# A change to a kernel

A Trainium2 kernel in Tile for eight cores. Each change is traced through the code before it is run; then its result is given, and at the end why.

## The inputs

From the reference program:

~~~python
D_MODEL = 1024
BATCH = 1
SEQ = 1024
DEPTH = 1
GRID_W = 64
Q_BLOCK = 128
ROPE_THETA = 10000.0
EPS = 1e-6
H_A = 8
QK_NOPE = 64
QK_ROPE = 32
V_DIM_A = 64
Q_LORA = 256
KV_LORA = 128
H_B = 8
KV_B = 2
HD_B = 64
D_FF = 4 * D_MODEL
PLE_DIM = 256
IN_SPLITS = [Q_LORA, KV_LORA + QK_ROPE, H_B * HD_B, KV_B * HD_B, KV_B * HD_B, D_MODEL, D_MODEL]
D_IN = sum(IN_SPLITS)
kernel_name = "hybrid_mla_axial_gqa_gated_block"
_drawn_inputs = setup_float32
def setup_float32(seed: int = 0) -> dict:
    key = jax.random.key(0)
    ks = jax.random.split(key, 24)
    f32 = jnp.float32
    def w(k, shape, fan_in):
        return jax.random.normal(k, shape, f32) * (fan_in ** -0.5)
    def gain(k, shape):
        return 1.0 + 0.05 * jax.random.normal(k, shape, f32)
    L = DEPTH
    return {
        "x": jax.random.normal(ks[0], (BATCH, SEQ, D_MODEL), f32),
        "p": jax.random.normal(ks[1], (DEPTH, BATCH, SEQ, PLE_DIM), f32),
        "g_mix": gain(ks[2], (L, D_MODEL)),
        "w_in": w(ks[3], (L, D_MODEL, D_IN), D_MODEL),
        "g_qa": gain(ks[4], (L, Q_LORA)),
        "w_qb": w(ks[5], (L, Q_LORA, H_A * (QK_NOPE + QK_ROPE)), Q_LORA),
        "g_kva": gain(ks[6], (L, KV_LORA)),
        "w_kvb": w(ks[7], (L, KV_LORA, H_A * (QK_NOPE + V_DIM_A)), KV_LORA),
        "g_qn": gain(ks[8], (L, HD_B)),
        "g_kn": gain(ks[9], (L, HD_B)),
        "w_oa": w(ks[10], (L, H_A * V_DIM_A, D_MODEL), H_A * V_DIM_A),
        "w_ob": w(ks[11], (L, H_B * HD_B, D_MODEL), H_B * HD_B),
        "w_o": w(ks[12], (L, D_MODEL, D_MODEL), D_MODEL),
        "g_mlp": gain(ks[13], (L, D_MODEL)),
        "w_up": w(ks[14], (L, D_MODEL, D_FF), D_MODEL),
        "w_down": w(ks[15], (L, D_FF, D_MODEL), D_FF),
        "g_ple": gain(ks[16], (L, D_MODEL)),
        "w_ple_gate": w(ks[17], (L, D_MODEL, D_MODEL), D_MODEL),
        "w_ple": w(ks[18], (L, PLE_DIM, D_MODEL), PLE_DIM),
        "g_final": gain(ks[19], (D_MODEL,)),
    }
def setup_float32(seed=0):
    import zlib
    import numpy as np
    out = dict(_drawn_inputs(seed))
    spreads = {}
    factors = {'g_mix': 8.0,
     'g_qa': 8.0,
     'g_kva': 8.0,
     'g_qn': 8.0,
     'g_kn': 8.0,
     'g_ple': 200.0,
     'g_mlp': 5.852,
     'p': 3.418,
     'w_ple_gate': 4.874,
     'w_ple': 3.408}
    for name, (base, spread) in spreads.items():
        noise = np.random.default_rng([zlib.crc32(name.encode()), seed]).standard_normal(out[name].shape)
        drawn = base * np.exp(spread * noise) if base else spread * noise
        out[name] = __import__('jax').numpy.asarray(drawn.astype(out[name].dtype))
    for name, factor in factors.items():
        out[name] = (out[name] * factor).astype(out[name].dtype)
    return out
def setup_inputs():
    return {k: jnp.asarray(v).astype(jnp.bfloat16) for k, v in setup_float32(0).items()}
~~~

## The kernel

This version passes the check below. Parts that the changes do not touch are left out, as marked.

~~~python
import numpy as np
import concourse.bass as bass
import concourse.tile as tile
from concourse import mybir
from concourse.libnrt import (
    PhysicalAddress,
    get_dma_mask_from_physical,
    logical_to_physical_core_id,
)
P = 128
S = 1024
D = 1024
NT = 8
F32 = mybir.dt.float32
F16 = mybir.dt.float16
BF16 = mybir.dt.bfloat16
ALU = mybir.AluOpType
ACTF = mybir.ActivationFunctionType
AX = mybir.AxisListType
EPS = 1e-6
SCALE_A = 96.0 ** -0.5
SCALE_B = 64.0 ** -0.5
GROUPS = [list(range(8))]
AXES = ("core_a", "core_b", "hbm")
def input_shard_spec():
    return {
        "x": (None, AXES, None),
        "p": (None, None, AXES, None),
        "w_up": (None, None, "hbm"),
        "w_down": (None, "hbm", None),
    }
# ... lines 32 to 35 left out
    def cs(pos):
        a = pos.astype(np.float32)[:, None] * inv[None, :]
        return np.cos(a), np.sin(a)
    c1, s1 = cs(t)
    cr, sr = cs(t // 64)
    cc, sc = cs(t % 64)
# ... lines 42 to 45 left out
def kernel(tc, ins, outs):
# ... lines 47 to 52 left out
    id16_d = nc.inline_tensor(np.eye(P, dtype=np.float16), name="id16")
    pid = nc.sync.partition_id()
    from contextlib import ExitStack
    with ExitStack() as es:
        E = mybir.EngineType
        es.enter_context(tc.manual_schedule(engines={E.PE, E.Activation, E.DVE, E.SP, E.Pool}))
        const = es.enter_context(tc.sbuf_pool(name="const", bufs=1))
        act = es.enter_context(tc.sbuf_pool(name="act", bufs=1))
        wk = es.enter_context(tc.sbuf_pool(name="wk", bufs=2))
# ... lines 62 to 64 left out
        ps = attn_es.enter_context(tc.psum_pool(name="ps", bufs=2))
        def big():
            return ps.tile([P, 1024], F32, name="big", tag="big")
        def mm(name="mm"):
            return ps.tile([P, 512], F32, name=name, tag="mm")
        def tp(dt=F16):
            return ps.tile([P, 1024], dt, name="tp", tag="tp", bufs=1)
        def ops():
            return ps.tile([P, 512], F32, name="o", tag="o", bufs=1)
        x_sb = act.tile([P, D], BF16, name="x_sb")
        nc.scalar.dma_start(out=x_sb[:], in_=x_in[:, :])
        def bcast(name, src, n, eng):
            t = const.tile([P, n], BF16, name=name)
            eng.dma_start(out=t[:], in_=src.partition_broadcast(P))
            return t
        g_mix = bcast("g_mix", ins["g_mix"][0], D, nc.scalar)
        id16 = const.tile([P, P], F16, name="id16s")
        nc.scalar.dma_start(out=id16[:], in_=id16_d[:, :])
        warm = const.tile([P, 512], BF16, name="warm")
        nc.vector.memset(warm[:], 0.0)
        warm2 = const.tile([P, 1], F32, name="warm2")
        nc.scalar.activation(warm2[:], warm[:, 0:1], ACTF.Exp)
        tab = const.tile([P, 192], F32, name="tab")
        nc.sync.dma_start(out=tab[:], in_=tab_d[bass.ds(pid * P, P), :])
        def w_cols(src, lo, n):
            t = ring.tile([P, 8, n], BF16, name="w", tag="w")
            nc.sync.dma_start(
                out=t[:], in_=src[:, lo : lo + n].rearrange("(k p) n -> p k n", p=P)
            )
            return t
        def w_rows(src, lo, nk):
            t = ring.tile([P, nk, D], BF16, name="w", tag="w")
            nc.sync.dma_start(
                out=t[:],
                in_=src[lo * P : (lo + nk) * P, :].rearrange("(k p) n -> p k n", p=P),
            )
            return t
        w_kv = ring.tile([P, 8, 416], BF16, name="w", tag="w")
        w_in_r = w_in.rearrange("(k p) n -> p k n", p=P)
        nc.sync.dma_start(out=w_kv[:, :, 0:160], in_=w_in_r[:, :, 256:416])
        nc.sync.dma_start(out=w_kv[:, :, 160:416], in_=w_in_r[:, :, 928:1184])
        g_kn = bcast("g_kn", ins["g_kn"][0], 64, nc.sync)
        g_kva = bcast("g_kva", ins["g_kva"][0], 128, nc.sync)
        w_kvb = const.tile([P, 1024], BF16, name="w_kvb")
        nc.sync.dma_start(out=w_kvb[:], in_=ins["w_kvb"][0])
        w_qB = w_cols(w_in, 416, 512)
        g_qn = bcast("g_qn", ins["g_qn"][0], 64, nc.sync)
        w_ql = w_cols(w_in, 0, 256)
        g_qa = bcast("g_qa", ins["g_qa"][0], 256, nc.sync)
        w_qb = const.tile([P, 2, 768], BF16, name="w_qb")
        nc.sync.dma_start(
            out=w_qb[:], in_=ins["w_qb"][0].rearrange("(k p) n -> p k n", p=P)
        )
        mhalf = const.tile([P, 8], F32, name="mhalf")
        nc.gpsimd.memset(mhalf[:], -0.5)
        kvt = attn.tile([P, 4, P], F16, name="kvt")
        nc.gpsimd.memset(kvt[:, 1, :], 0.0)
        nc.gpsimd.memset(kvt[:, 1, 0:1], 1.0)
        nc.gpsimd.memset(kvt[:, 1, 96:97], 1.0)
        nc.gpsimd.memset(kvt[:, 2:4, 64:128], 0.0)
        nc.gpsimd.memset(kvt[:, 2:4, 64:65], 1.0)
        payB = attn.tile([P, 386], F16, name="payB")
        nc.gpsimd.memset(payB[:, 320:321], 1.0)
        nc.gpsimd.memset(payB[:, 385:386], 1.0)
        payK = attn.tile([P, 8, P], F16, name="payK")
        payV = attn.tile([P, 8, 65], F16, name="payV")
        nc.gpsimd.memset(payV[:, :, 64:65], 1.0)
        idb = const.tile([P, P], BF16, name="idb")
        h2P = act.tile([P, 8, P], BF16, name="h2P")
        f_in = act.tile([P, D], BF16, name="f_in")
        qtA = attn.tile([P, 8, P], F16, name="qtA")
        nc.gpsimd.memset(qtA[:], 0.0)
        qtB = attn.tile([P, 8, P], F16, name="qtB")
# ... lines 138 to 142 left out
        def fold(g, sc, name):
            cg = const.tile([P, 64], F32, name=name + "c")
            sg = const.tile([P, 64], F32, name=name + "s")
# ... lines 146 to 157 left out
        def rsqrt(ss, n, k=1, name="r"):
            ms = wk.tile([P, k], F32, name="ms", tag="ms%d" % k)
            nc.vector.tensor_scalar(
                ms[:], ss, 1.0 / n, EPS, op0=ALU.mult, op1=ALU.add
            )
            r = act.tile([P, k], F32, name=name)
            nc.gpsimd.tensor_tensor(r[:], ms[:], mhalf[:, :k], ALU.pow)
            return r
        gat = act.tile([P, 2, 8, 512], BF16, name="gat")
        nc.vector.memset(gat[:], 0.0)
        ss0 = act.tile([P, 1], F32, name="ss0")
        h = attn.tile([P, D], F16, name="h")
        nc.scalar.activation(h[:], x_sb[:], ACTF.Square, accum_out=ss0[:])
        r0 = rsqrt(ss0[:], D, name="r0")
        nc.vector.scalar_tensor_tensor(
            h[:], x_sb[:], r0[:], g_mix[:], op0=ALU.mult, op1=ALU.mult
        )
        def transpose_halves(src, dst, dt, ident):
            for hh in range(2):
                pt = (
                    ps.tile([P, 512], dt, name="o", tag="o", bufs=1)
                    if hh else ps.tile([P, 512], dt, name="tp", tag="tp", bufs=1)
                )
                for k in range(4):
                    c = (4 * hh + k) * P
                    nc.tensor.transpose(pt[:, k * P : (k + 1) * P], src[:, c : c + P], ident[:])
                ptv = pt[:].rearrange("p (k t) -> p k t", k=4)
                if hh:
                    nc.scalar.copy(dst[:, 4:8, :], ptv)
                else:
                    nc.vector.tensor_copy(dst[:, 0:4, :], ptv)
        def keep_warm(n):
            wp = big()
            for _ in range(n):
                nc.tensor.matmul(wp[:, 0:512], warm[:, 0:P], warm[:], start=True, stop=True)
        keep_warm(13)
        hT = attn.tile([P, 8, P], F16, name="hT")
        transpose_halves(h, hT, F16, id16)
        cgk, sgk = fold(g_kn, 1.0, "fk")
        tabq = const.tile([P, 64], F32, name="tabq")
        nc.vector.tensor_scalar_mul(tabq[:], tab[:, 0:64], SCALE_A)
        def proj(dst, hTt, w, n, lo=0, kk=8, k0=0, start=True, stop=True):
            for k in range(kk):
                nc.tensor.matmul(
                    dst, hTt[:, k0 + k, :], w[:, k, lo : lo + n],
                    start=start and k == 0, stop=stop and k == kk - 1,
                )
        zx = mm("zx")
        zy = mm("zy")
        zq = ps.tile([P, 512], F32, name="o", tag="o", bufs=1)
        zqB = big()
        for k in range(8):
            nc.tensor.matmul(zx[:, 0:160], hT[:, k, :], w_kv[:, k, 128:288], start=k == 0, stop=k == 7)
# ... lines 211 to 217 left out
        sq = wk.tile([P, 512], BF16, name="sq", tag="sq")
        ssc = act.tile([P, 3], F32, name="ssc")
# ... lines 220 to 231 left out
        rc = act.tile([P, 3], F32, name="rc")
        nc.gpsimd.tensor_scalar_add(rc[:], ssc[:], EPS)
        nc.gpsimd.tensor_tensor(rc[:], rc[:], mhalf[:, 0:3], ALU.pow)
        w_kk = const.tile([P, 512], BF16, name="w_kk")
# ... lines 236 to 239 left out
        t1 = wk.tile([P, 128], F32, name="t1k", tag="t1k")
        t2 = wk.tile([P, 128], F32, name="t2k", tag="t2k")
        t3 = wk.tile([P, 32], F32, name="t3", tag="t3")
        t4 = wk.tile([P, 32], F32, name="t4", tag="t4")
# ... lines 244 to 257 left out
        for t in range(2):
            nc.vector.tensor_tensor(
                t4[:, 16 * t : 16 * t + 16], zpe[:, 16 - 16 * t : 32 - 16 * t],
                s1[:, 16 * t : 16 * t + 16], ALU.mult,
            )
        nc.vector.tensor_add(t1[:], t1[:], t2[:])
# ... lines 264 to 269 left out
        nc.vector.scalar_tensor_tensor(
            kvt[:, 0, :], zy[:, 0:128], rc[:, 0:1], g_kva[:], op0=ALU.mult, op1=ALU.mult
        )
        ptk = ps.tile([P, 512], F16, name="mm", tag="mm")
        for i in (1, 2, 3):
            nc.tensor.transpose(ptk[:, i * P : (i + 1) * P], kvt[:, i, :], id16[:])
        ptc = tp()
        nc.tensor.transpose(ptc[:, 0:P], kvt[:, 0, :], id16[:])
        nc.vector.tensor_copy(payB[:, 0:256], ptk[:, 256:512])
        ckT = attn.tile([P, P], F16, name="ckT")
        nc.vector.tensor_copy(ckT[:], ptc[:, 0:P])
        everyB = attn.tile([P, 8, 386], F16, name="everyB")
        kA = [attn.tile([P, 8, 4, P], F16, name="kA%d" % i) for i in range(2)]
        vA = attn.tile([P, 8, 8, 65], F16, name="vA")
        def after(d, inst):
            tc.add_manual_dep(
                d.ins, inst.ins.name,
                mybir.DependencyInfo(mybir.DependencyClass.Sync, mybir.DependencyReason.DATA),
                reason="exchange first",
            )
        cc = es.enter_context(tc.collective(
            replica_groups=GROUPS,
            shared_outs=[everyB[:], kA[0][:], vA[:], kA[1][:], h2P[:], f_in[:], gat[:]],
            sems=10,
        ))
        cc.remote_dma_broadcast_einops(
            everyB[:], payB[:], remote_sem=cc.sems[0], repeat="R p f -> S p R f"
        )
        proj(zqB[:, 0:512], hT, w_qB, 512)
        sq3 = wk.tile([P, 512], F32, name="sq3", tag="pr", bufs=3)
        pKv = payK[:].rearrange("p (e o) t -> p e o t", o=2)
        for o in range(2):
            lo = 64 - 64 * o
            nc.scalar.copy(
                pKv[lo : lo + 64, :, o, :],
                ptk[lo : lo + 64, P : 2 * P].unsqueeze(1).to_broadcast([64, 4, P]),
            )
        nc.scalar.activation(sq3[:], zqB[:, 0:512], ACTF.Square, scale=0.125)
        cgq, sgq = fold(g_qn, SCALE_B, "fq")
        ssB = act.tile([P, 8], F32, name="ssB")
        nc.vector.tensor_reduce(
            ssB[:], sq3[:].rearrange("p (h d) -> p h d", h=8), axis=AX.X, op=ALU.add
        )
        rB = act.tile([P, 8], F32, name="rB")
        nc.gpsimd.tensor_scalar_add(rB[:], ssB[:], EPS)
        nc.gpsimd.tensor_tensor(rB[:], rB[:], mhalf[:, 0:8], ALU.pow)
        b1 = wk.tile([P, 512], F32, name="b1", tag="pr", bufs=3)
        b2 = wk.tile([P, 512], F32, name="b2", tag="pr", bufs=3)
# ... lines 318 to 346 left out
        for i, (dst, src) in enumerate((
            (kA[0][:].rearrange("p r h t -> p r (h t)"), payK[:, 0:4, :].rearrange("p h t -> p (h t)")),
            (vA[:].rearrange("p r h t -> p r (h t)"), payV[:].rearrange("p h t -> p (h t)")),
            (kA[1][:].rearrange("p r h t -> p r (h t)"), payK[:, 4:8, :].rearrange("p h t -> p (h t)")),
        )):
# ... lines 352 to 356 left out
        ssq = act.tile([P, 1], F32, name="ssq")
        sq2 = wk.tile([P, 512], BF16, name="sq", tag="sq")
# ... lines 359 to 361 left out
        rq = act.tile([P, 1], F32, name="rq")
# ... lines 363 to 374 left out
        cq = attn.tile([P, 256], F16, name="cq")
# ... lines 376 to 378 left out
        qTB = attn.tile([P, 8, P], F16, name="qTB")
        nc.vector.tensor_copy(qTB[:], ptB[:].rearrange("p (k t) -> p k t", k=8))
        nc.gpsimd.tensor_copy(idb[:], id16[:])
        for sem, t in zip(cc.sems[0:4], (everyB, kA[0], vA, kA[1])):
            cc.wait_inc(sem, 16, acquire=[t[:]])
        w_g = []
        for j in range(4):
            t = ring.tile([P, 8, 512], BF16, name="w", tag="w")
# ... lines 387 to 393 left out
        p_sb = act.tile([P, 256], BF16, name="p_sb")
        nc.sync.dma_start(out=p_sb[:], in_=p_in[:, :])
        w_ple = const.tile([P, 2, D], BF16, name="w_ple")
# ... lines 397 to 403 left out
        g_ple = bcast("g_ple", ins["g_ple"][0], D, nc.sync)
        g_fin = bcast("g_fin", ins["g_final"][:], D, nc.sync)
        tq1 = wk.tile([P, 8, 32], F32, name="tq1", tag="tq1")
        tq2 = wk.tile([P, 8, 32], F32, name="tq2", tag="tq2")
        qTA = attn.tile([P, 8, P], F16, name="qTA")
        qa = []
        def latent_proj():
            ptq = tp()
            for k in range(2):
                nc.tensor.transpose(ptq[:, k * P : (k + 1) * P], cq[:, k * P : (k + 1) * P], id16[:])
            cqT = attn.tile([P, 2, P], F16, name="cqT")
            nc.scalar.copy(cqT[:], ptq[:, 0:256].rearrange("p (k t) -> p k t", k=2))
            for hh in range(2):
                t = mm("qa")
                proj(t[:, 0:384], cqT, w_qb, 384, lo=384 * hh, kk=2)
                qa.append(t)
        def latent_q(b):
            qav = qa[b][:, 0:384].rearrange("p (h d) -> p h d", h=4)
            qtv = qtA[:, 4 * b : 4 * b + 4, :].rearrange("p (e o) d -> p e o d", o=2)
            zr = qav[:, :, 64:96]
            nc.vector.tensor_tensor(
                tq1[:, 4 * b : 4 * b + 4, :], zr,
                tabq[:, 0:32].unsqueeze(1).to_broadcast([P, 4, 32]), ALU.mult,
            )
            for t in range(2):
                nc.vector.tensor_tensor(
                    tq2[:, 4 * b : 4 * b + 4, 16 * t : 16 * t + 16],
                    zr[:, :, 16 - 16 * t : 32 - 16 * t],
                    tabq[:, 32 + 16 * t : 48 + 16 * t].unsqueeze(1).to_broadcast([P, 4, 16]),
                    ALU.mult,
                )
            for o in range(2):
                src = qav.rearrange("p (e o) d -> p e o d", o=2)[:, :, o, 0:64]
                nc.scalar.activation(
                    qtv[:, :, o, 64 * o : 64 * o + 64], src, ACTF.Copy, scale=SCALE_A
                )
                nc.gpsimd.tensor_add(
                    qtv[:, :, o, 64 - 32 * o : 96 - 32 * o],
                    tq1[:, 4 * b : 4 * b + 4, :].rearrange("p (e o) d -> p e o d", o=2)[:, :, o, :],
                    tq2[:, 4 * b : 4 * b + 4, :].rearrange("p (e o) d -> p e o d", o=2)[:, :, o, :],
                )
        def latent_qT():
            pt = tp()
            for k in range(8):
                nc.tensor.transpose(pt[:, k * P : (k + 1) * P], qtA[:, k, :], id16[:])
            nc.scalar.copy(qTA[:], pt[:].rearrange("p (k t) -> p k t", k=8))
        tg = act.tile([P, 2048], F16, name="tg")
        def gate(j):
            zg = mm("zg")
            proj(zg[:], hT, w_g[j], 512)
            sl = slice(512 * j, 512 * j + 512)
            nc.scalar.activation(tg[:, sl], zg[:], ACTF.Tanh, scale=0.5)
            nc.gpsimd.tensor_scalar(tg[:, sl], tg[:, sl], 0.5, 0.5, op0=ALU.mult, op1=ALU.add)
        pw = act.tile([P, D], F32, name="pw")
        NH = 16
# ... lines 459 to 461 left out
        qT = [qTB[:, h_, :] for h_ in range(8)] + [qTA[:, h_, :] for h_ in range(8)]
        def keys(i, lo, n):
            if i < 8:
                c = P * (i // 4)
                return everyB[:, lo : lo + n, c : c + P] if n > 1 else everyB[:, lo, c : c + P]
            hd = i - 8
            t = kA[hd // 4]
            return t[:, lo : lo + n, hd % 4, :] if n > 1 else t[:, lo, hd % 4, :]
        def vals(i, k):
            if i < 8:
                c = 256 + 65 * (i // 4)
                return everyB[:, k, c : c + 65]
            return vA[:, k, i - 8, :]
        q2s, prs = {}, {}
        o_cur = [None]
        oT = act.tile([P, 8, P], F16, name="oT")
        def scores(i):
            s_ = big()
            for hh in range(2):
                nc.tensor.matmul(
                    s_[:, 512 * hh : 512 * hh + 512], qT[i], keys(i, 4 * hh, 4),
                    start=True, stop=True,
                )
            t, hd, col = qtok[i]
            nc.vector.tensor_reduce(
                t[:, hd, col : col + 1], s_[:], axis=AX.X, op=ALU.max, negate=True
            )
        def shifted_q(i):
            t, hd, col = qtok[i]
            pt = tp()
            nc.tensor.transpose(pt[:, 0:P], t[:, hd, :], id16[:])
            q2 = wk.tile([P, P], F16, name="q2", tag="q2", bufs=3)
            nc.vector.tensor_copy(q2[:], pt[:, 0:P])
            q2s[i] = q2
        def probs(i):
            q2 = q2s.pop(i)
            pr = wk.tile([P, 8, P], F16, name="pr", tag="pr", bufs=3)
            for half in range(2):
                st = mm("st")
                for k in range(4):
                    nc.tensor.matmul(
                        st[:, P * k : P * k + P], keys(i, 4 * half + k, 1), q2[:],
                        start=True, stop=True,
                    )
                nc.scalar.activation(
                    pr[:, 4 * half : 4 * half + 4, :],
                    st[:].rearrange("p (k t) -> p k t", k=4), ACTF.Exp,
                )
            prs[i] = pr
        def values(i):
            pr = prs.pop(i)
            if i % 4 == 0:
                o_cur[0] = ops()
            o_ps = o_cur[0]
            c = 65 * (i % 4)
            for k in range(8):
                nc.tensor.matmul(
                    o_ps[:, c : c + 65], pr[:, k, :], vals(i, k), start=k == 0, stop=k == 7
                )
            if i % 4 == 3:
                grp = i // 4
                ov = o_ps[:, 0:260].rearrange("p (h d) -> p h d", h=4)
                rl = act.tile([P, 4], F32, name="rl%d" % grp)
                nc.vector.reciprocal(rl[:].unsqueeze(2), ov[:, :, 64:65])
                o_sb = act.tile([P, 256], F16, name="o_sb%d" % grp)
                nc.vector.tensor_tensor(
                    o_sb[:].rearrange("p (h d) -> p h d", h=4), ov[:, :, 0:64],
                    rl[:].unsqueeze(2).to_broadcast([P, 4, 64]), ALU.mult,
                )
                done.append((grp, o_sb))
        def flush():
            while done:
                grp, o_sb = done.pop(0)
                pt = tp()
                for k in range(2):
                    nc.tensor.transpose(
                        pt[:, k * P : (k + 1) * P], o_sb[:, k * P : (k + 1) * P], id16[:]
                    )
                nc.scalar.copy(
                    oT[:, 2 * grp : 2 * grp + 2, :],
                    pt[:, 0:256].rearrange("p (k t) -> p k t", k=2),
                )
        done = []
        fill = {
            0: latent_proj, 1: lambda: (latent_q(0), latent_q(1)), 3: latent_qT,
            8: lambda: gate(0), 16: lambda: gate(1), 17: lambda: gate(2), 18: lambda: gate(3),
        }
        for i in range(NH + 3):
            if i < NH:
                scores(i)
            if 0 <= i - 1 < NH:
                shifted_q(i - 1)
            if 0 <= i - 2 < NH:
                probs(i - 2)
            if i == NH:
                flush()
            if 0 <= i - 3 < NH:
                values(i - 3)
            if i in fill:
                fill[i]()
        flush()
        attn_es.close()
        late = es.enter_context(tc.sbuf_pool(name="late", bufs=1, reuse_waits="tile"))
        psl = es.enter_context(tc.psum_pool(name="psl", bufs=6, reuse_waits="tile"))
        def bank(name="bank"):
            return psl.tile([P, 512], F32, name=name, tag="bank")
        def transpose_half(src, dst, hh, dt, ident):
            pt = psl.tile([P, 512], dt, name="tpl", tag="tpl", bufs=2)
            for k in range(4):
                c = (4 * hh + k) * P
                nc.tensor.transpose(pt[:, k * P : (k + 1) * P], src[:, c : c + P], ident[:])
            ptv = pt[:].rearrange("p (k t) -> p k t", k=4)
            if hh:
                nc.scalar.copy(dst[:, 4:8, :], ptv)
            else:
                nc.vector.tensor_copy(dst[:, 0:4, :], ptv)
        def embed():
            ptp = psl.tile([P, 512], BF16, name="tpl", tag="tpl", bufs=2)
            for k in range(2):
                nc.tensor.transpose(ptp[:, k * P : (k + 1) * P], p_sb[:, k * P : (k + 1) * P], idb[:])
            pT = act.tile([P, 2, P], BF16, name="pT")
            nc.scalar.copy(pT[:], ptp[:, 0:256].rearrange("p (k t) -> p k t", k=2))
            for hh in range(2):
                pp = bank("pp")
                proj(pp[:], pT, w_ple, 512, lo=512 * hh, kk=2)
                nc.scalar.activation(pw[:, 512 * hh : 512 * hh + 512], pp[:], ACTF.Copy, scale=0.5)
        m1 = late.tile([P, D], F16, name="m1")
        m2 = late.tile([P, D], F16, name="m2")
        mg = late.tile([P, D], F16, name="mg")
        mgT = late.tile([P, 8, P], F16, name="mgT")
        for hh in range(2):
            sl = slice(512 * hh, 512 * hh + 512)
            yb = bank("yb")
            proj(yb[:], oT, w_ob, 512, lo=512 * hh, kk=4)
            nc.vector.tensor_tensor(m2[:, sl], yb[:], tg[:, 1024 + 512 * hh : 1536 + 512 * hh], ALU.mult)
        for hh in range(2):
            sl = slice(512 * hh, 512 * hh + 512)
            ya = bank("ya")
            for k in range(4):
                nc.tensor.matmul(
                    ya[:], oT[:, 4 + k, :], w_oa[:, k, sl], start=k == 0, stop=k == 3
                )
            nc.vector.tensor_tensor(m1[:, sl], ya[:], tg[:, sl], ALU.mult)
            nc.vector.tensor_tensor(mg[:, sl], m1[:, sl], m2[:, sl], ALU.add)
        transpose_half(mg, mgT, 0, F16, id16)
        transpose_half(mg, mgT, 1, F16, id16)
        def residual(acc, base, scale, g, name, post=1.0):
            x1 = late.tile([P, D], F32, name="x_" + name, tag="x_" + name)
            ssn = act.tile([P, 2], F32, name="ss_" + name)
            hn = late.tile([P, D], BF16, name="h_" + name)
            hnT = late.tile([P, 8, P], BF16, name="hT_" + name)
            def square(hh):
                sl = slice(512 * hh, 512 * hh + 512)
                jk = wk.tile([P, 512], BF16, name="sq", tag="sq")
                nc.scalar.activation(
                    jk[:], x1[:, sl], ACTF.Square, scale=1.0 / 32, accum_out=ssn[:, hh : hh + 1]
                )
            for hh in range(2):
                sl = slice(512 * hh, 512 * hh + 512)
                if scale is None:
                    nc.vector.tensor_tensor(x1[:, sl], acc[hh][:], base[:, sl], ALU.add)
                else:
                    nc.vector.scalar_tensor_tensor(
                        x1[:, sl], acc[hh][:], scale, base[:, sl], op0=ALU.mult, op1=ALU.add
                    )
                nc.vector.scalar_tensor_tensor(
                    hn[:, sl], x1[:, sl], post, g[:, sl], op0=ALU.mult, op1=ALU.mult
                )
                if hh == 0:
                    transpose_half(hn, hnT, 0, BF16, idb)
                    square(0)
            ms = act.tile([P, 1], F32, name="ms_" + name)
            def finish():
                transpose_half(hn, hnT, 1, BF16, idb)
                square(1)
                nc.gpsimd.tensor_tensor(ms[:], ssn[:, 0:1], ssn[:, 1:2], ALU.add)
                nc.gpsimd.tensor_scalar_add(ms[:], ms[:], EPS)
            return x1, hnT, ms, finish
        xo = [bank("xo") for _ in range(2)]
        for j in range(2):
            for hh in range(2):
                proj(
                    xo[hh][:], mgT, w_o[j], 512, lo=512 * hh,
                    kk=4, k0=4 * j, start=j == 0, stop=j == 1,
                )
        embed()
        x1, h2T, ms1, finish_h2T = residual(xo, x_sb, None, g_mlp, "1")
        def to_sibling(dst, src, sem):
            for arm in tc.SwitchCoreId([E.Pool], n=128):
                there = logical_to_physical_core_id(arm.logical ^ 1)
                pa = PhysicalAddress.from_phys(there)
                cc.remote_dma(
                    dst[:], src[:], remote_sem=sem, pid=pa.pnc, routing_id=pa.rid,
                    dma_engine_mask=get_dma_mask_from_physical(arm.pa.phys, there),
                )
            cc.wait_inc(sem, 16, acquire=[dst[:]])
        w_u = [w_cols(ins["w_up"][0], 512 * c, 512) for c in range(4)]
        r2 = act.tile([P, 1], F32, name="r2")
        uT = [late.tile([P, 16, P], BF16, name="uT%d" % i) for i in range(2)]
        def up_part(up, c, hT_, ks):
            for f in range(4):
                for k in ks:
                    nc.tensor.matmul(
                        up[:, f * P : (f + 1) * P], w_u[c][:, k, f * P : (f + 1) * P],
                        hT_[:, k, :], start=k == 0, stop=k == 7,
                    )
        def up_out(up, c, dst):
            rl = wk.tile([P, 512], F32, name="rl", tag="pr", bufs=3)
            nc.scalar.activation(rl[:], up[:], ACTF.Relu)
            nc.vector.tensor_tensor(
                dst[:, 4 * c : 4 * c + 4, :], rl[:].rearrange("p (f t) -> p f t", f=4),
                rl[:].rearrange("p (f t) -> p f t", f=4), ALU.mult,
            )
        up4 = [bank("up") for _ in range(4)]
        for f in range(4):
            for k in range(4):
                nc.tensor.matmul(
                    up4[f][:, 0:P], w_u[0][:, k, f * P : (f + 1) * P], h2T[:, k, :],
                    start=k == 0, stop=False,
                )
        finish_h2T()
        to_sibling(h2P, h2T, cc.sems[4])
        w_d = []
        for c in range(4):
            t = ring.tile([P, 4, D], BF16, name="w", tag="w")
            d = nc.sync.dma_start(
                out=t[:],
                in_=ins["w_down"][0][512 * c : 512 * c + 512, :].rearrange("(k p) n -> p k n", p=P),
            )
            w_d.append(t)
            if c == 0:
                w_d0 = d
        wpg = [w_cols(ins["w_ple_gate"][0], 512 * hh, 512) for hh in range(2)]
        for f in range(4):
# ... lines 696 to 700 left out
            rl = wk.tile([P, 512], F32, name="rl", tag="pr", bufs=3)
# ... lines 702 to 710 left out
        for c in range(4):
            up = bank("up")
            up_part(up, c, h2P, range(8))
            up_out(up, c, uT[1])
        def down_proj(src):
            f_ = [bank("f") for _ in range(2)]
            for hh in range(2):
                for c in range(4):
                    proj(
                        f_[hh][:], src, w_d[c], 512, lo=512 * hh,
                        kk=4, k0=4 * c, start=c == 0, stop=c == 3,
                    )
            return f_
        fp = down_proj(uT[1])
        part = late.tile([P, D], BF16, name="part")
        nc.vector.tensor_copy(part[:, 0:512], fp[0][:])
        nc.scalar.copy(part[:, 512:1024], fp[1][:])
        to_sibling(f_in, part, cc.sems[5])
        f_ps = down_proj(uT[0])
        for hh in range(2):
            sl = slice(512 * hh, 512 * hh + 512)
            nc.vector.scalar_tensor_tensor(
                x1[:, sl], f_in[:, sl], r2[:], x1[:, sl], op0=ALU.mult, op1=ALU.add
            )
        x2, h3T, ms2, finish_h3T = residual(f_ps, x1, r2[:], g_ple, "2", post=0.5)
        chunks = ((0, 512), (512, 256), (768, 256))
        x2p = late.tile([P, D], F32, name="x2p")
        nc.gpsimd.tensor_tensor(x2p[:, 0:512], x2[:, 0:512], pw[:, 0:512], ALU.add)
        zp = [bank("zp") for _ in chunks]
        def gate_part(i, ks):
            lo, n = chunks[i]
            for k in ks:
                nc.tensor.matmul(
                    zp[i][:, 0:n], h3T[:, k, :],
                    wpg[lo // 512][:, k, lo % 512 : lo % 512 + n], start=k == 0, stop=k == 7,
                )
        for i in range(3):
            gate_part(i, range(4))
        finish_h3T()
        r3h = act.tile([P, 1], F32, name="r3h")
        nc.gpsimd.tensor_tensor(r3h[:], ms2[:], mhalf[:, 0:1], ALU.pow)
        nc.gpsimd.tensor_tensor(x2p[:, 512:1024], x2[:, 512:1024], pw[:, 512:1024], ALU.add)
        x3 = late.tile([P, D], F32, name="x3", tag="x_1")
        x3g = late.tile([P, D], F32, name="x3g")
        ss3 = act.tile([P, 3], F32, name="ss3")
        for i, (lo, n) in enumerate(chunks):
            gate_part(i, range(4, 8))
            sl = slice(lo, lo + n)
            th = wk.tile([P, 512], F32, name="th", tag="pr", bufs=3)
            nc.scalar.activation(th[:, 0:n], zp[i][:, 0:n], ACTF.Tanh, scale=r3h[:])
            nc.vector.tensor_tensor(th[:, 0:n], th[:, 0:n], pw[:, sl], ALU.mult)
            nc.vector.tensor_tensor(x3[:, sl], th[:, 0:n], x2p[:, sl], ALU.add)
            jk = wk.tile([P, 512], BF16, name="sq", tag="sq")
            nc.scalar.activation(
                jk[:, 0:n], x3[:, sl], ACTF.Square, scale=1.0 / 32, accum_out=ss3[:, i : i + 1]
            )
            if i == 0:
                nc.gpsimd.tensor_tensor(x3g[:, sl], x3[:, sl], g_fin[:, sl], ALU.mult)
        nc.vector.tensor_tensor(x3g[:, 512:1024], x3[:, 512:1024], g_fin[:, 512:1024], ALU.mult)
        r3 = act.tile([P, 1], F32, name="r3")
        nc.vector.scalar_tensor_tensor(
            r3[:], ss3[:, 0:1], EPS, ss3[:, 1:2], op0=ALU.add, op1=ALU.add
        )
        nc.vector.tensor_add(r3[:], r3[:], ss3[:, 2:3])
        nc.gpsimd.tensor_tensor(r3[:], r3[:], mhalf[:, 0:1], ALU.pow)
        fin = late.tile([P, D], BF16, name="fin")
        nc.vector.tensor_scalar_mul(fin[:, 0:512], x3g[:, 0:512], r3[:])
        nc.scalar.activation(fin[:, 512:768], x3g[:, 512:768], ACTF.Copy, scale=r3[:])
        nc.vector.tensor_scalar_mul(fin[:, 768:1024], x3g[:, 768:1024], r3[:])
        total = [0, 0]
        for arm in tc.SwitchCoreId([E.Pool], n=128):
            me = arm.logical % 8
            here = arm.pa
            there = logical_to_physical_core_id(arm.logical - me)
            pa = PhysicalAddress.from_phys(there)
            counts = [
                bin(get_dma_mask_from_physical(
                    logical_to_physical_core_id(arm.logical - me + r), there
                )).count("1")
                for r in range(8)
            ]
            sums = [sum(counts[0:4]), sum(counts[4:8])]
            assert total in ([0, 0], sums)
            total = sums
            for hh in range(2):
                sl = slice(512 * hh, 512 * hh + 512)
                cc.remote_dma(
                    gat[:, hh, me, :], fin[:, sl], remote_sem=cc.sems[6 + 2 * hh + me // 4],
                    pid=pa.pnc, routing_id=pa.rid,
                    dma_engine_mask=get_dma_mask_from_physical(here.phys, there),
                )
            if me:
                for hh in range(2):
                    for g in range(2):
                        for _ in range(total[g] // 16):
                            cc.remote_sem_update(
                                cc.sems[6 + 2 * hh + g], pid=here.pnc, routing_id=here.rid,
                                dma_engine_mask=get_dma_mask_from_physical(here.phys, here.phys),
                            )
        ov = out[0].rearrange("(r p) (h f) -> p h r f", r=8, h=2)
        for hh in range(2):
            for g in range(2):
                cc.wait_inc(
                    cc.sems[6 + 2 * hh + g], total[g], acquire=[gat[:, hh, 4 * g : 4 * g + 4, :]]
                )
                nc.sync.dma_start(
                    out=ov[:, hh, 4 * g : 4 * g + 4, :], in_=gat[:, hh, 4 * g : 4 * g + 4, :]
                )
~~~

## The check

Each version is built for the chip and then run in the instruction-level simulator with its race detector on. The run must end, and the outputs must be finite and agree with the reference within bounds. A version can fail by a data race, a semaphore race, a deadlock, NaN or inf, wrong values, a read of memory that it has not written, or a refusal by the build. The simulator fills memory that was never written with NaN and refuses most reads of bytes that still belong to an earlier tile. Tile gives a tile its slot at its first write; tiles of one tag take their slots in the order in which the code first writes them, while other ready work may be reordered; a deadlock over slots is found when the kernel is built.

## Change 1, to the kernel above

~~~diff
--- before.py
+++ after.py
@@ -111,10 +111,6 @@
         g_qn = bcast("g_qn", ins["g_qn"][0], 64, nc.sync)
         w_ql = w_cols(w_in, 0, 256)
         g_qa = bcast("g_qa", ins["g_qa"][0], 256, nc.sync)
-        w_qb = const.tile([P, 2, 768], BF16, name="w_qb")
-        nc.sync.dma_start(
-            out=w_qb[:], in_=ins["w_qb"][0].rearrange("(k p) n -> p k n", p=P)
-        )
         mhalf = const.tile([P, 8], F32, name="mhalf")
         nc.gpsimd.memset(mhalf[:], -0.5)
         kvt = attn.tile([P, 4, P], F16, name="kvt")
@@ -186,8 +182,8 @@
                     nc.scalar.copy(dst[:, 4:8, :], ptv)
                 else:
                     nc.vector.tensor_copy(dst[:, 0:4, :], ptv)
-        def keep_warm(n):
-            wp = big()
+        def keep_warm(n, other=False):
+            wp = ps.tile([P, 512], F32, name="o", tag="o", bufs=1) if other else big()
             for _ in range(n):
                 nc.tensor.matmul(wp[:, 0:512], warm[:, 0:P], warm[:], start=True, stop=True)
         keep_warm(13)
@@ -275,26 +271,30 @@
             nc.tensor.transpose(ptk[:, i * P : (i + 1) * P], kvt[:, i, :], id16[:])
         ptc = tp()
         nc.tensor.transpose(ptc[:, 0:P], kvt[:, 0, :], id16[:])
-        nc.vector.tensor_copy(payB[:, 0:256], ptk[:, 256:512])
+        pay_done = nc.vector.tensor_copy(payB[:, 0:256], ptk[:, 256:512])
         ckT = attn.tile([P, P], F16, name="ckT")
         nc.vector.tensor_copy(ckT[:], ptc[:, 0:P])
         everyB = attn.tile([P, 8, 386], F16, name="everyB")
         kA = [attn.tile([P, 8, 4, P], F16, name="kA%d" % i) for i in range(2)]
         vA = attn.tile([P, 8, 8, 65], F16, name="vA")
+        cc = es.enter_context(tc.collective(
+            replica_groups=GROUPS,
+            shared_outs=[everyB[:], kA[0][:], vA[:], kA[1][:], h2P[:], f_in[:], gat[:]],
+            sems=11,
+        ))
+        cc.remote_dma_broadcast_einops(
+            everyB[:], payB[:], remote_sem=cc.sems[0], repeat="R p f -> S p R f"
+        )
         def after(d, inst):
             tc.add_manual_dep(
                 d.ins, inst.ins.name,
                 mybir.DependencyInfo(mybir.DependencyClass.Sync, mybir.DependencyReason.DATA),
                 reason="exchange first",
             )
-        cc = es.enter_context(tc.collective(
-            replica_groups=GROUPS,
-            shared_outs=[everyB[:], kA[0][:], vA[:], kA[1][:], h2P[:], f_in[:], gat[:]],
-            sems=10,
-        ))
-        cc.remote_dma_broadcast_einops(
-            everyB[:], payB[:], remote_sem=cc.sems[0], repeat="R p f -> S p R f"
-        )
+        w_qb = const.tile([P, 2, 768], BF16, name="w_qb")
+        after(nc.sync.dma_start(
+            out=w_qb[:], in_=ins["w_qb"][0].rearrange("(k p) n -> p k n", p=P)
+        ), pay_done)
         proj(zqB[:, 0:512], hT, w_qB, 512)
         sq3 = wk.tile([P, 512], F32, name="sq3", tag="pr", bufs=3)
         pKv = payK[:].rearrange("p (e o) t -> p e o t", o=2)
@@ -530,21 +530,24 @@
                 )
                 done.append((grp, o_sb))
         def flush():
-            while done:
-                grp, o_sb = done.pop(0)
-                pt = tp()
+            pt = tp()
+            lo = 2 * done[0][0]
+            n = 2 * len(done)
+            for m, (grp, o_sb) in enumerate(done):
                 for k in range(2):
-                    nc.tensor.transpose(
-                        pt[:, k * P : (k + 1) * P], o_sb[:, k * P : (k + 1) * P], id16[:]
-                    )
-                nc.scalar.copy(
-                    oT[:, 2 * grp : 2 * grp + 2, :],
-                    pt[:, 0:256].rearrange("p (k t) -> p k t", k=2),
-                )
+                    c = (2 * m + k) * P
+                    nc.tensor.transpose(pt[:, c : c + P], o_sb[:, k * P : (k + 1) * P], id16[:])
+            nc.vector.tensor_copy(
+                oT[:, lo : lo + n, :], pt[:, 0 : n * P].rearrange("p (k t) -> p k t", k=n)
+            )
+            done.clear()
         done = []
         fill = {
-            0: latent_proj, 1: lambda: (latent_q(0), latent_q(1)), 3: latent_qT,
-            8: lambda: gate(0), 16: lambda: gate(1), 17: lambda: gate(2), 18: lambda: gate(3),
+            0: lambda: keep_warm(3, True),
+            1: lambda: (latent_proj(), keep_warm(3, True), latent_q(0), latent_q(1)),
+            4: latent_qT,
+            8: lambda: gate(0), 15: lambda: gate(1),
+            16: lambda: (flush(), gate(2)), 17: lambda: gate(3),
         }
         for i in range(NH + 3):
             if i < NH:
@@ -553,8 +556,6 @@
                 shifted_q(i - 1)
             if 0 <= i - 2 < NH:
                 probs(i - 2)
-            if i == NH:
-                flush()
             if 0 <= i - 3 < NH:
                 values(i - 3)
             if i in fill:
@@ -572,19 +573,18 @@
                 nc.tensor.transpose(pt[:, k * P : (k + 1) * P], src[:, c : c + P], ident[:])
             ptv = pt[:].rearrange("p (k t) -> p k t", k=4)
             if hh:
-                nc.scalar.copy(dst[:, 4:8, :], ptv)
+                nc.vector.tensor_copy(dst[:, 4:8, :], ptv)
             else:
-                nc.vector.tensor_copy(dst[:, 0:4, :], ptv)
-        def embed():
-            ptp = psl.tile([P, 512], BF16, name="tpl", tag="tpl", bufs=2)
-            for k in range(2):
-                nc.tensor.transpose(ptp[:, k * P : (k + 1) * P], p_sb[:, k * P : (k + 1) * P], idb[:])
-            pT = act.tile([P, 2, P], BF16, name="pT")
-            nc.scalar.copy(pT[:], ptp[:, 0:256].rearrange("p (k t) -> p k t", k=2))
-            for hh in range(2):
-                pp = bank("pp")
-                proj(pp[:], pT, w_ple, 512, lo=512 * hh, kk=2)
-                nc.scalar.activation(pw[:, 512 * hh : 512 * hh + 512], pp[:], ACTF.Copy, scale=0.5)
+                nc.scalar.copy(dst[:, 0:4, :], ptv)
+        ptp = psl.tile([P, 512], BF16, name="tpl", tag="tpl", bufs=2)
+        for k in range(2):
+            nc.tensor.transpose(ptp[:, k * P : (k + 1) * P], p_sb[:, k * P : (k + 1) * P], idb[:])
+        pT = act.tile([P, 2, P], BF16, name="pT")
+        nc.scalar.copy(pT[:], ptp[:, 0:256].rearrange("p (k t) -> p k t", k=2))
+        def embed(hh):
+            pp = bank("pp")
+            proj(pp[:], pT, w_ple, 512, lo=512 * hh, kk=2)
+            nc.scalar.activation(pw[:, 512 * hh : 512 * hh + 512], pp[:], ACTF.Copy, scale=0.5)
         m1 = late.tile([P, D], F16, name="m1")
         m2 = late.tile([P, D], F16, name="m2")
         mg = late.tile([P, D], F16, name="mg")
@@ -631,9 +631,9 @@
                     transpose_half(hn, hnT, 0, BF16, idb)
                     square(0)
             ms = act.tile([P, 1], F32, name="ms_" + name)
+            square(1)
             def finish():
                 transpose_half(hn, hnT, 1, BF16, idb)
-                square(1)
                 nc.gpsimd.tensor_tensor(ms[:], ssn[:, 0:1], ssn[:, 1:2], ALU.add)
                 nc.gpsimd.tensor_scalar_add(ms[:], ms[:], EPS)
             return x1, hnT, ms, finish
@@ -644,7 +644,7 @@
                     xo[hh][:], mgT, w_o[j], 512, lo=512 * hh,
                     kk=4, k0=4 * j, start=j == 0, stop=j == 1,
                 )
-        embed()
+        embed(0)
         x1, h2T, ms1, finish_h2T = residual(xo, x_sb, None, g_mlp, "1")
         def to_sibling(dst, src, sem):
             for arm in tc.SwitchCoreId([E.Pool], n=128):
@@ -672,6 +672,7 @@
                 dst[:, 4 * c : 4 * c + 4, :], rl[:].rearrange("p (f t) -> p f t", f=4),
                 rl[:].rearrange("p (f t) -> p f t", f=4), ALU.mult,
             )
+        embed(1)
         up4 = [bank("up") for _ in range(4)]
         for f in range(4):
             for k in range(4):
@@ -726,63 +727,11 @@
         nc.vector.tensor_copy(part[:, 0:512], fp[0][:])
         nc.scalar.copy(part[:, 512:1024], fp[1][:])
         to_sibling(f_in, part, cc.sems[5])
-        f_ps = down_proj(uT[0])
-        for hh in range(2):
-            sl = slice(512 * hh, 512 * hh + 512)
-            nc.vector.scalar_tensor_tensor(
-                x1[:, sl], f_in[:, sl], r2[:], x1[:, sl], op0=ALU.mult, op1=ALU.add
-            )
-        x2, h3T, ms2, finish_h3T = residual(f_ps, x1, r2[:], g_ple, "2", post=0.5)
-        chunks = ((0, 512), (512, 256), (768, 256))
-        x2p = late.tile([P, D], F32, name="x2p")
-        nc.gpsimd.tensor_tensor(x2p[:, 0:512], x2[:, 0:512], pw[:, 0:512], ALU.add)
-        zp = [bank("zp") for _ in chunks]
-        def gate_part(i, ks):
-            lo, n = chunks[i]
-            for k in ks:
-                nc.tensor.matmul(
-                    zp[i][:, 0:n], h3T[:, k, :],
-                    wpg[lo // 512][:, k, lo % 512 : lo % 512 + n], start=k == 0, stop=k == 7,
-                )
-        for i in range(3):
-            gate_part(i, range(4))
-        finish_h3T()
-        r3h = act.tile([P, 1], F32, name="r3h")
-        nc.gpsimd.tensor_tensor(r3h[:], ms2[:], mhalf[:, 0:1], ALU.pow)
-        nc.gpsimd.tensor_tensor(x2p[:, 512:1024], x2[:, 512:1024], pw[:, 512:1024], ALU.add)
-        x3 = late.tile([P, D], F32, name="x3", tag="x_1")
-        x3g = late.tile([P, D], F32, name="x3g")
-        ss3 = act.tile([P, 3], F32, name="ss3")
-        for i, (lo, n) in enumerate(chunks):
-            gate_part(i, range(4, 8))
-            sl = slice(lo, lo + n)
-            th = wk.tile([P, 512], F32, name="th", tag="pr", bufs=3)
-            nc.scalar.activation(th[:, 0:n], zp[i][:, 0:n], ACTF.Tanh, scale=r3h[:])
-            nc.vector.tensor_tensor(th[:, 0:n], th[:, 0:n], pw[:, sl], ALU.mult)
-            nc.vector.tensor_tensor(x3[:, sl], th[:, 0:n], x2p[:, sl], ALU.add)
-            jk = wk.tile([P, 512], BF16, name="sq", tag="sq")
-            nc.scalar.activation(
-                jk[:, 0:n], x3[:, sl], ACTF.Square, scale=1.0 / 32, accum_out=ss3[:, i : i + 1]
-            )
-            if i == 0:
-                nc.gpsimd.tensor_tensor(x3g[:, sl], x3[:, sl], g_fin[:, sl], ALU.mult)
-        nc.vector.tensor_tensor(x3g[:, 512:1024], x3[:, 512:1024], g_fin[:, 512:1024], ALU.mult)
-        r3 = act.tile([P, 1], F32, name="r3")
-        nc.vector.scalar_tensor_tensor(
-            r3[:], ss3[:, 0:1], EPS, ss3[:, 1:2], op0=ALU.add, op1=ALU.add
-        )
-        nc.vector.tensor_add(r3[:], r3[:], ss3[:, 2:3])
-        nc.gpsimd.tensor_tensor(r3[:], r3[:], mhalf[:, 0:1], ALU.pow)
-        fin = late.tile([P, D], BF16, name="fin")
-        nc.vector.tensor_scalar_mul(fin[:, 0:512], x3g[:, 0:512], r3[:])
-        nc.scalar.activation(fin[:, 512:768], x3g[:, 512:768], ACTF.Copy, scale=r3[:])
-        nc.vector.tensor_scalar_mul(fin[:, 768:1024], x3g[:, 768:1024], r3[:])
         total = [0, 0]
         for arm in tc.SwitchCoreId([E.Pool], n=128):
             me = arm.logical % 8
             here = arm.pa
             there = logical_to_physical_core_id(arm.logical - me)
-            pa = PhysicalAddress.from_phys(there)
             counts = [
                 bin(get_dma_mask_from_physical(
                     logical_to_physical_core_id(arm.logical - me + r), there
@@ -792,21 +741,78 @@
             sums = [sum(counts[0:4]), sum(counts[4:8])]
             assert total in ([0, 0], sums)
             total = sums
+            for n_sem in range(4):
+                for _ in range(total[n_sem % 2] // 16):
+                    cc.remote_sem_update(
+                        cc.sems[6 + n_sem if me else 10], pid=here.pnc, routing_id=here.rid,
+                        dma_engine_mask=get_dma_mask_from_physical(here.phys, here.phys),
+                    )
+        f_ps = down_proj(uT[0])
+        for hh in range(2):
+            sl = slice(512 * hh, 512 * hh + 512)
+            nc.vector.scalar_tensor_tensor(
+                x1[:, sl], f_in[:, sl], r2[:], x1[:, sl], op0=ALU.mult, op1=ALU.add
+            )
+        x2, h3T, ms2, finish_h3T = residual(f_ps, x1, r2[:], g_ple, "2", post=0.5)
+        chunks = ((0, 512), (512, 256), (768, 256))
+        zp = [bank("zp") for _ in chunks]
+        def gate_part(i, ks):
+            lo, n = chunks[i]
+            for k in ks:
+                nc.tensor.matmul(
+                    zp[i][:, 0:n], h3T[:, k, :],
+                    wpg[lo // 512][:, k, lo % 512 : lo % 512 + n], start=k == 0, stop=k == 7,
+                )
+        for i in range(3):
+            gate_part(i, range(4))
+        finish_h3T()
+        r3h = act.tile([P, 1], F32, name="r3h")
+        nc.gpsimd.tensor_tensor(r3h[:], ms2[:], mhalf[:, 0:1], ALU.pow)
+        x3 = late.tile([P, D], F32, name="x3", tag="x_1")
+        x3g = late.tile([P, D], F32, name="x3g")
+        ss3 = act.tile([P, 3], F32, name="ss3")
+        ths = []
+        for i, (lo, n) in enumerate(chunks):
+            gate_part(i, range(4, 8))
+            th = wk.tile([P, 512], F32, name="th", tag="pr", bufs=3)
+            nc.scalar.activation(th[:, 0:n], zp[i][:, 0:n], ACTF.Tanh, scale=r3h[:])
+            ths.append(th)
+        for i, (lo, n) in enumerate(chunks):
+            sl = slice(lo, lo + n)
+            th = ths[i]
+            nc.vector.scalar_tensor_tensor(
+                th[:, 0:n], th[:, 0:n], 1.0, pw[:, sl], op0=ALU.add, op1=ALU.mult
+            )
+            eng = nc.gpsimd if i == 0 else nc.vector
+            eng.tensor_tensor(x3[:, sl], th[:, 0:n], x2[:, sl], ALU.add)
+            jk = wk.tile([P, 512], BF16, name="sq", tag="sq")
+            nc.scalar.activation(
+                jk[:, 0:n], x3[:, sl], ACTF.Square, scale=1.0 / 32, accum_out=ss3[:, i : i + 1]
+            )
+            if i == 0:
+                nc.gpsimd.tensor_tensor(x3g[:, sl], x3[:, sl], g_fin[:, sl], ALU.mult)
+        nc.vector.tensor_tensor(x3g[:, 512:1024], x3[:, 512:1024], g_fin[:, 512:1024], ALU.mult)
+        r3 = act.tile([P, 1], F32, name="r3")
+        nc.vector.scalar_tensor_tensor(
+            r3[:], ss3[:, 0:1], EPS, ss3[:, 1:2], op0=ALU.add, op1=ALU.add
+        )
+        nc.vector.tensor_add(r3[:], r3[:], ss3[:, 2:3])
+        nc.gpsimd.tensor_tensor(r3[:], r3[:], mhalf[:, 0:1], ALU.pow)
+        fin = late.tile([P, D], BF16, name="fin")
+        nc.vector.tensor_scalar_mul(fin[:, 0:512], x3g[:, 0:512], r3[:])
+        nc.scalar.activation(fin[:, 512:768], x3g[:, 512:768], ACTF.Copy, scale=r3[:])
+        nc.vector.tensor_scalar_mul(fin[:, 768:1024], x3g[:, 768:1024], r3[:])
+        for arm in tc.SwitchCoreId([E.Pool], n=128):
+            me = arm.logical % 8
+            there = logical_to_physical_core_id(arm.logical - me)
+            pa = PhysicalAddress.from_phys(there)
             for hh in range(2):
                 sl = slice(512 * hh, 512 * hh + 512)
                 cc.remote_dma(
                     gat[:, hh, me, :], fin[:, sl], remote_sem=cc.sems[6 + 2 * hh + me // 4],
                     pid=pa.pnc, routing_id=pa.rid,
-                    dma_engine_mask=get_dma_mask_from_physical(here.phys, there),
-                )
-            if me:
-                for hh in range(2):
-                    for g in range(2):
-                        for _ in range(total[g] // 16):
-                            cc.remote_sem_update(
-                                cc.sems[6 + 2 * hh + g], pid=here.pnc, routing_id=here.rid,
-                                dma_engine_mask=get_dma_mask_from_physical(here.phys, here.phys),
-                            )
+                    dma_engine_mask=get_dma_mask_from_physical(arm.pa.phys, there),
+                )
         ov = out[0].rearrange("(r p) (h f) -> p h r f", r=8, h=2)
         for hh in range(2):
             for g in range(2):
~~~

### Trace

1. Hunks in diff order.
 - `w_qb` (const, [P,2,768]) is allocated and loaded later.
 - `keep_warm` gains `other`, which takes tag "o" (one slot).
 - `pay_done` names the copy into `payB`; `cc` is entered before `after` is defined and takes 11 semaphores; the `w_qb` load depends on `pay_done`.
 - `flush` batches all groups into one `tp` tile and one vector copy.
 - `fill` is rescheduled, and the `i == NH` flush moves into `fill[16]`.
 - `transpose_half` swaps its copy engines.
 - `embed` splits: `ptp`/`pT` early, `embed(0)` and `embed(1)` apart.
 - `square(1)` leaves `finish`.
 - The self-increments of semaphores 6 to 9 move ahead of `down_proj(uT[0])`; core 0 increments `sems[10]`.
 - `x2p` goes; the tail computes `(th+1)*pw + x2` and holds three `th` tiles.
 - A second switch sends `fin`.

2. `w_qb`. Who reads it first? Among printed lines only `proj(t[:, 0:384], cqT, w_qb, 384, ...)` in `latent_proj`, now run at i=1. Its writer is the load passed to `after`, traced before the loop under the same name, so the read-after-write is tracked. `d.ins` and `inst.ins.name` are taken from instruction results, in the form `after` needs. Could the SP queue block for ever on `pay_done`? That copy needs `ptk`, hence `kvt`, `w_kv`, `g_kn`, `tab`: all loads issued on SP or ACT before `w_qb`. Nothing ahead of `pay_done` needs a load behind it. No cycle.

3. `cc` before `after`: no use of `after` appears between, and the `everyB`, `kA`, `vA`, `h2P`, `f_in`, `gat` tiles all exist by then. `sems[10]` is the eleventh entry of 11, in range.

4. `keep_warm(3, True)` at i=0. The only "o" slot was held by `zq`. Could PE wait on a reader that waits on PE? `zq`'s readers lie in left-out lines, but the query chain ends in `cq`, written before the loop; those readers precede the loop in program order and need no loop matmul. Each warm matmul writes [P,512] F32 = 2048 bytes, one bank, with `start=True`. Nobody reads it. At i=1 the slot passes to the second warm tile, and at i=3 to `ops()`, whose `start=k == 0` overwrites. Closed by the slot order: warm, warm, group 0.

5. Loop, first trips. i=0: `scores(0)`, warm. i=1: `scores(1)`, `shifted_q(0)` (tp), then `latent_proj`: tp again after the copy into `q2`, two `mm` tiles filling both slots, then warm, `latent_q(0)`, `latent_q(1)`. i=2: `probs(0)` asks for two `mm` slots; both `qa` tiles have their last readers (the `ACTF.Copy` activations and the vector multiplies) traced at i=1, before any Exp. No deadlock. i=4: `latent_qT` writes `qTA`; its first reader is `scores(8)` at i=8, and that head's max column is written after the transposes read `qtA`. `_tables`, `fold` and the `qtok` line are not all printed, but none is altered.

6. Last trips. i=14 runs `values(11)`, so group 2 joins `done`. i=15: `values(12)` takes "o" anew after the group 2 normalisation. i=16: `values(13)`, then `flush`: groups 0, 1, 2, `lo`=0, n=6, columns 0 to 767 of 1024. The rearranged view is 6 by 128 into `oT[:, 0:6]`. i=18: `values(15)` appends group 3; the final `flush` has `lo`=6, n=2. Is `done` ever empty at `done[0]`? No, the two calls find three groups and one. `oT` is complete. Gates 0 to 3 still run once each, and `tg` is read only afterwards.

7. PSUM in the late phase: 6 "bank" plus 2 "tpl" = 8 banks. "tpl": `ptp` slot 0, `mg` half 0 slot 1, `mg` half 1 slot 0 after the `pT` copy. "bank": yb, yb, ya, ya, xo, xo take 0 to 5; `embed(0)` takes 0, `embed(1)` takes 1, `up4` takes 2 to 5. Slots 4 and 5 need `xo` read; the vector reads of both halves are in `residual`, before `up4`. In the PE queue `embed(1)` follows only the half-0 transposes. `pw` is whole before the tail reads it. Space shrinks by `x2p`.

8. `square(1)` is called after both halves of `x1` are written; `ssn[:, 1:2]` is written before `finish` reads it. `transpose_half` still fills 0:4 and 4:8, once each, and ACT and DVE may both read PSUM.

9. Tail algebra. `pw` carries 0.5, and the old `th*pw + x2 + pw` equals `(th+1)*pw + x2`. Three `th` tiles live together under "pr" with `bufs=3`; the earlier `rl` tiles are already consumed by DVE. On GpSimd the operands are `th`, `x2`, `x3`, all SBUF; the Trainium skill bars that engine only from PSUM. `x3` shares tag "x_1" with `x1`: could its first write, now on GpSimd, land before `x1` is read? The last readers are the `residual` "2" vector adds, traced earlier; the slot release carries a wait to GpSimd. The matmul groups stay in their own banks, and the second halves use `start=False`.

10. Semaphores. For `me` nonzero, `n_sem` = 2*hh+g receives `total[g] // 16` updates, the same counts as the old nested loops. Waits remain `total[g]` on 6 to 9. Core 0's 6 to 9 receive only the eight cores' payloads, core r landing on `6 + 2*hh + r // 4`: the sum of counts over each four, as before. Does issuing self-increments before the payload let a wait pass wrongly? On core r only its own updates feed 6 to 9, and `gat` there receives no remote write; its bytes come from the memset. On core 0 no self-increment touches a waited semaphore. `total` is set in the first switch, before the second and the waits.

11. `sems[10]`: core 0 increments it 2*(total[0]+total[1])/16 times, and no wait consumes it. No wait can be met by the wrong increment, since there is none. Whether a clear at the collective's exit is ordered after those increments is not in the printed lines, and the Trainium skill does not say. It stays open, though the updates are issued well before the final payload waits.

12. The second switch reads `fin` after all three of its writes; `there`, `pa` and `me` are recomputed in each arm, and the mask uses `arm.pa.phys`. The old names are not reused stale.

13. Weighing: slots, shapes, values and queue orders all close. The riskiest new access is the early self-increment with the unwaited `sems[10]`; `cc.sems[6 + n_sem if me else 10]` keeps it off every semaphore on which core 0 waits. The remaining doubt is an exit-time semaphore check. The forecast is a pass.

Verdict before the run: it passes the check (chance of passing: 75 in 100).

### Result

The version failed with a semaphore race.

~~~text
concourse.bass_interp.WorkerRaceCondition: Worker process crashed during simulation: 1 (exit code 1)
Worker 1 raised bass_rust.SemaphoreRace: Pool (I-5492) clears semaphore 111:collective_10_88 from 192 to 0 but is not ordered after these increments of it, which may then land after it:
core 0 (I-1771) (incremented it to 16)
core 0 (I-1772) (incremented it to 32)
core 0 (I-1773) (incremented it to 48)
core 0 (I-1774) (incremented it to 64)
core 0 (I-1775) (incremented it to 80)
core 0 (I-1776) (incremented it to 96)
core 0 (I-1777) (incremented it to 112)
core 0 (I-1778) (incremented it to 128)
~~~

## Trying a fix

Semaphore 111, `collective_10_88`, is `sems[10]`. The message says its clear from 192 is unordered after core 0's increments; eight of the twelve are listed, I-1771 to I-1778. They come from `cc.sems[6 + n_sem if me else 10]`: 192 is 2*(`total[0]`+`total[1]`), in steps of 16. Steps 11 and 13 left this clear in doubt. No `cc.wait_inc` announces `sems[10]`, so the wait for announced counts at the kernel's end leaves it out. The change added that line. A repair can announce every increment or send none. One update of 16 on every core, announced once after the switches, gives all cores the same count and leaves no arm empty. Semaphores 6 to 9 are already announced and keep their early updates on nonzero cores. No other printed semaphore lacks a wait.

~~~diff
--- before.py
+++ after.py
@@ -742,8 +742,8 @@
             assert total in ([0, 0], sums)
             total = sums
-            for n_sem in range(4):
-                for _ in range(total[n_sem % 2] // 16):
+            for n_sem in (range(5) if me else (4,)):
+                for _ in range(total[n_sem % 2] // 16 if n_sem < 4 else 1):
                     cc.remote_sem_update(
-                        cc.sems[6 + n_sem if me else 10], pid=here.pnc, routing_id=here.rid,
+                        cc.sems[6 + n_sem], pid=here.pnc, routing_id=here.rid,
                         dma_engine_mask=get_dma_mask_from_physical(here.phys, here.phys),
                     )
@@ -815,4 +815,5 @@
                 )
         ov = out[0].rearrange("(r p) (h f) -> p h r f", r=8, h=2)
+        cc.wait_inc(cc.sems[10], 16, acquire=[f_in[:]])
         for hh in range(2):
             for g in range(2):
~~~

Each core now raises `sems[10]` once by 16 and announces 16, so the end of the kernel waits for it before the clear. Nonzero cores still send `total[g] // 16` updates to 6 to 9, and core 0 sends none there. `f_in` has had its last reader, so acquiring it again holds no compute. The remaining risks are how a second acquire of `f_in` is tracked and a second fault hidden by this one. No space is added, and a pass is likely. Chance of passing: 82 in 100.

The patched version passed the check.

The run confirms that one announced update of 16 on each core orders the clear of `sems[10]`; it was not run on a chip. The patch cures the fault and keeps the early updates of slots 6 to 9. It gives up nothing of the change. On core 0 one update of slot 10 replaces twelve; each other core gains one, and the added wait serves only slot 10. The loop change alone was not tested.

## Why change 1 failed

The rule comes from the message: a clear must be ordered after every earlier increment of the semaphore, which may otherwise land after it. Before the change `if me:` kept core 0 from sending self-updates, and slots 6 to 9, which the other cores raised, were announced.

No version was run on a chip. There no wait reads slot 10, and the updates are issued well before the final payload, but nothing makes the clear wait for them to land.

The trace in hindsight. Step 11 went wrong. It found the place, noted "no wait consumes it", then left the order of the clear open and discounted it because the updates are "issued well before the final payload waits". That is issue order on Pool, not completion of a remote semaphore write, and a wait on slots 6 to 9 says nothing about slot 10. Step 13 named "an exit-time semaphore check" as the remaining doubt, forecast a pass all the same, and credited the same line with safety, since it stays off the waited slots. Being off every waited slot was the defect.

The printed code showed it: the last loop's `cc.wait_inc(` calls cover 6 to 9, earlier ones cover 0 to 5, and none covers 10. The forecast should have been a failure by a semaphore race. Step 11's formula for the number of increments was right, and step 10 holds for slots 6 to 9.

To carry over. When a change adds increments to a collective's semaphore, find the `cc.wait_inc` that announces them on that same slot and core; if a slot is incremented and never announced, and nothing else orders the increments before its clear at the end, the clear races with them.
